# A change to a kernel

A Trainium2 kernel in raw Bass. Each change is traced through the code before it is run; then its result is given, and at the end why.

## The inputs

From the reference program:

~~~python
D_MODEL = 1024
BATCH = 1
SEQ = 512
DEPTH = 2
N_META = 16
EPS = 1e-6
A_HEADS = 4
A_WIDTH = D_MODEL
A_HEAD_DIM = A_WIDTH // A_HEADS
A_CHUNK = 64
B_WIDTH = D_MODEL
B_BLOCKS = 8
B_BLOCK_DIM = B_WIDTH // B_BLOCKS
B_CONV = 4
LRU_C = 8.0
C_HEADS = D_MODEL // 128
C_QK_DIM = D_MODEL // (2 * C_HEADS)
C_V_DIM = 2 * C_QK_DIM
ROT_DIM = C_QK_DIM // 4
ROPE_THETA = 500000.0
Q_BLOCK = 128
D_FF = 4 * D_MODEL
N_AB = (DEPTH + 1) // 2
N_C = DEPTH // 2
AB_SPLITS = [A_WIDTH, A_WIDTH, A_WIDTH, A_WIDTH, A_HEADS, A_HEADS, B_WIDTH, B_WIDTH]
AB_IN = sum(AB_SPLITS)
C_SPLITS = [C_HEADS * 2 * C_QK_DIM, C_HEADS * 2 * C_QK_DIM, C_HEADS * C_V_DIM]
C_IN = sum(C_SPLITS)
HEAD_DIM = 64
N_EVEN = (DEPTH + 1) // 2
N_ODD = DEPTH // 2
NORM_EPS = 1e-6
D_FF_2 = ((8 * D_MODEL // 3 + 255) // 256) * 256
POOL_WINDOWS = (2, 4, 8, 16)
POOL_GROUPS = len(POOL_WINDOWS)
POOL_WIDTH = D_MODEL // 4
POOL_GC = POOL_WIDTH // POOL_GROUPS
ATTN_Q_HEADS = (3 * D_MODEL // 4) // HEAD_DIM
def setup_inputs(seed=0):
    out = dict(first_inputs(seed))
    for name, value in second_inputs(seed + 1).items():
        if name != "x":
            out[name + "_2"] = value
    return out
def setup_inputs(seed=0):
    import zlib
    import numpy as np
    out = dict(_drawn_inputs(seed))
    spreads = {}
    factors = {'lru_b_r': 64.0,
     'lru_b_i': 52.262,
     'ev_sink_2': 8.0,
     'cv_dw_b_2': 6.577,
     'cv_ln_g_2': 4.577,
     'cv_ln_b_2': 26.56,
     'ssm_conv_b_2': 3.775,
     'ssm_D_2': 10.31,
     'ssm_norm_w_2': 5.222}
    for name, (base, spread) in spreads.items():
        noise = np.random.default_rng([zlib.crc32(name.encode()), seed]).standard_normal(out[name].shape)
        drawn = base * np.exp(spread * noise) if base else spread * noise
        out[name] = jnp.asarray(drawn.astype(out[name].dtype))
    for name, factor in factors.items():
        out[name] = (out[name] * factor).astype(out[name].dtype)
    return out
~~~

## The kernel

This version passes the check below. Parts that the changes do not touch are left out, as marked.

~~~python
import math
from contextlib import ExitStack
import numpy as np
import concourse.bass as bass
from concourse import mybir
P = 128
D = 1024
DT = D // P
META = 16
SEQ = 512
T1 = META + SEQ
T2 = SEQ
A_HEADS, A_DIM = 4, 256
# ... lines 14 to 23 left out
HD = 64
# ... lines 25 to 28 left out
SSM_HEADS, SSM_GROUPS = 16, 4
# ... lines 30 to 63 left out
N_CHUNKS = CHUNKS["end"]
VEC = {}
def _vecs():
# ... lines 67 to 74 left out
    VEC["end"] = n
# ... lines 76 to 85 left out
def build(nc, xT, weights, vecs, mats, lru_w, pool_w, rope1, rope2, pool_inv, out):
    f32, f32r = mybir.dt.float32, mybir.dt.float32r
    ALU, ACT, AX = mybir.AluOpType, mybir.ActivationFunctionType, mybir.AxisListType
    tt, stt, ts = nc.vector.tensor_tensor, nc.vector.scalar_tensor_tensor, nc.vector.tensor_scalar
    mm = nc.tensor.matmul
    ctx = ExitStack()
    with ctx:
        def sb(name, shape, dt=f32):
            return ctx.enter_context(nc.sbuf_tensor(name, shape, dt))
        def sem(name):
            return ctx.enter_context(nc.semaphore(name))
        H = sb("resid", [P, DT, T1])
        x_at = nc.sbuf_base
        XH, XL = sb("x_hi", [P, DT, T1], f32r), sb("x_lo", [P, DT, T1], f32r)
        y_at = nc.sbuf_base
        YH, YL = sb("y_hi", [P, DT, T1], f32r), sb("y_lo", [P, DT, T1], f32r)
        XA = nc.alloc_sbuf_tensor_at("x_space", [P, 2 * DT * T1], f32, offset=x_at)
        YA = nc.alloc_sbuf_tensor_at("y_space", [P, 2 * DT * T1], f32, offset=y_at)
        RAW = sb("w_raw", [P, 4, DT * P])
        WH, WL = sb("w_hi", [P, 2, DT * P], f32r), sb("w_lo", [P, 2, DT * P], f32r)
        ident = sb("ident", [P, P])
        MATS = sb("mats", [P, 8, P])
        mask_ge, mask_le, rot1, rot2 = (MATS[:, i, :] for i in range(4))
        dup = [MATS[:, 4 + i, :] for i in range(2)]
        rot_dup = [MATS[:, 6 + i, :] for i in range(2)]
        ones = sb("ones", [P, P])
        V = sb("vecs_sb", [P, VEC["end"]])
        PW = sb("pool_w_sb", [P, 2, P])
        ROPE = sb("rope_sb", [P, 2, T1])
        SM = sb("small", [P, 64])
# ... lines 116 to 122 stand in the diff
        RES = nc.alloc_sbuf_tensor_at("w_resident", [P, 10, DT * P], f32r, offset=ar_at + 4 * 8 * T1)
        RES_A = nc.alloc_sbuf_tensor_at("w_resident_a", [P, 4, DT * P], f32r, offset=ar_at)
        RES_B = nc.alloc_sbuf_tensor_at("w_resident_b", [P, 6, DT * P], f32r, offset=ar_at + 4 * 16 * T1)
        SELB = sb("head_select", [P, 32], mybir.dt.bfloat16)
        mask_gb = sb("mask_ge_bf16", [P, P], mybir.dt.bfloat16)
        def area(at, tiles, width=T1):
            return AR[:, at * T1:at * T1 + tiles * width].rearrange("p (f t) -> p f t", t=width)
        G = ctx.enter_context(nc.psum_tensor("psum", [P, 8, 512], f32))
        GF = G[:, :, :].rearrange("p b n -> p (b n)")
        SCR = area(29, 6)
        SQ = [SCR[:, i, :] for i in range(2)]
        VAR, DEV = SCR[:, 4, 0:T2], SCR[:, 5, 0:T2]
        HSQ = [area(23 + i, 1)[:, 0, :] for i in range(4)]
        HROOT = [area(19 + i, 1)[:, 0, :] for i in range(4)]
        EPS_COL = SM[:, 60:61]
# ... lines 138 to 149 left out
        half_done, prep_squared, term_ready, added_up = (sem(k) for k in (
            "half_done", "prep_squared", "term_ready", "added_up"))
        x_high, x_low, final_tile, updated = sem("x_high"), sem("x_low"), sem("final_tile"), sem("updated")
        hn_sq, hn_pair, hn_sum, hn_dev = (sem(k) for k in ("hn_sq", "hn_pair", "hn_sum", "hn_dev"))
        sq_in, sum_in, var_in, std_in = sem("sq_in"), sem("sum_in"), sem("var_in"), sem("std_in")
        h_ready, h_high, h_low = sem("h_ready"), sem("h_high"), sem("h_low")
        silu_done = sem("silu_done")
        ones_ready = sem("ones_ready")
# ... lines 158 to 164 stand in the diff
            "e_pool", "e_pm", "e_dup", "e_kd", "e_rot", "e_rope", "e_vt", "e_vc", "e_mask", "e_s", "e_mx", "e_e", "e_sk",
            "e_pt", "e_ptc", "e_ptd", "e_pv", "e_o", "e_ot", "inv_loaded",
            "o_dt", "o_ab", "o_tr", "o_ft", "o_xe", "o_cv", "o_si", "o_xt", "o_xc", "o_cb", "o_cc", "o_xs", "o_of", "o_oe", "o_bc",
            "o_gp", "o_w", "o_m", "o_y", "o_yd", "o_z", "o_g", "o_gc", "o_mu", "o_xm", "o_sl")}
        block = ctx.enter_context(nc.Block())
        def is1(n):
            return n < CHUNKS["c_out"]
# ... lines 172 to 180 left out
        def fours(eng, count, step, peel=False, start=0):
            full = count // 4
            looped = full - 1 if peel else full
# ... lines 184 to 196 left out
            for i in range(looped, full):
                for c in range(4):
                    step(i, c)
            for c in range(count - 4 * full):
                step(full, c)
# ... lines 202 to 204 left out
        CLOSING = {"final": ("mlp1_down3", 8), "f0p": ("ffn0_down2", 6), "evenp": ("e_out", 8), "f1p": ("ffn1_down2", 6),
# ... lines 206 to 248 left out
        def split_high(act, n, i, c):
            act.wait_ge(raw_loaded[(n + c) % 4], 16 * (i + (n + c) // 4 + 1))
            at = n + 4 * i + c if isinstance(i, int) else None
            if at in FREE_AT:
                act.wait_ge(tile_done, FREE_AT[at])
# ... lines 254 to 256 left out
            nc.scalar.activation(weight_parts(n, i, c)[0][:, 0:w], RAW[:, (n + c) % 4, 0:w], ACT.Copy).then_inc(high_ready, 1)
        def pool_stream(pool, begin, end):
            def one(n, i, c):
# ... lines 260 to 264 left out
                nc.gpsimd.tensor_tensor(wl[:, 0:w], RAW[:, (n + c) % 4, 0:w], wh[:, 0:w], ALU.subtract).then_inc(low_ready, 1)
            at = begin
            for a, b in ALONE:
                a, b = max(a, at), min(b, end)
                if a < b:
# ... lines 270 to 272 left out
                    at = b
            fours(pool, end - at, lambda i, c: one(at, i, c))
        def product(pe, n, count, hi, lo, kt=8, start=0, follow=False, parts=None):
# ... lines 276 to 280 left out
            def step(i, c, waits=False):
# ... lines 282 to 287 left out
                for k in range(kt):
                    if waits:
                        pe.wait_ge(h_low, parts + k + 1)
# ... lines 291 to 314 left out
        def take_scaled(dve, n, count, dst, offset=0):
# ... lines 316 to 321 left out
        def take_scaled_add(dve, n, count, dst, w):
            def step(i, c):
# ... lines 324 to 326 left out
                tt(toks(t, n), acc(n, c), toks(RS[:, 0:w], n), ALU.mult).then_inc(psum_free, 1)
# ... lines 328 to 330 left out
        def split_act(act, name, his, w, start=0):
            for f, hi in enumerate(his, start):
                tmp = SCR[:, 2 + f % 2, 0:w]
                act.wait_ge(h_ready, READY_AT[name] + f + 1)
                nc.scalar.activation(hi, tmp, ACT.Copy).then_inc(h_high, 1)
# ... lines 336 to 343 left out
        at = ready = 0
# ... lines 345 to 358 left out
        CLOSES = list(CLOSING)
# ... lines 360 to 381 left out
        def high_part(act, name, f, w):
            r = resid(not wide(name))[f]
            nc.scalar.activation(parts_of(name)[0][:, f, 0:w], r, ACT.Copy, scale=prep_gain(name, f)).then_inc(x_high, 1)
        def low_part(dve, name, f, w):
# ... lines 386 to 388 left out
            stt(lo[:, f, 0:w], r, prep_gain(name, f), hi[:, f, 0:w], ALU.mult, ALU.subtract).then_inc(x_low, 1)
# ... lines 390 to 408 left out
        def root_dve(dve, name, w, scale=1.0):
# ... lines 410 to 414 left out
            nc.vector.reciprocal(RCOL[:, 0:n], SCOL[:, 0:n]).then_inc(root_ready, 1)
        def scale_act(act, name, w, func):
            act.wait_ge(spread, SUMS.index(name) + 1)
            nc.scalar.activation(RS[:, 0:w], GF[:, 3072:3072 + w], func).then_inc(scale_ready, 1)
# ... lines 419 to 466 left out
        def first_tiles(pe, name, n, more=None):
# ... lines 468 to 472 left out
            def passes(c, k):
                o = acc(n, c)
                parts = o.shape[1]
# ... lines 476 to 503 left out
        def first_dve(dve, name, n):
# ... lines 505 to 507 left out
            else:
                k = WIDE_SUMS.index(name)
                dve.wait_ge(wide_summed, 16 * (k + 1))
                ts(VAR, G[:, 4, :], 1.0 / D, EPS, ALU.mult, ALU.add).then_inc(wide_mean, 1)
# ... lines 512 to 542 left out
        BY_POOL = {name: [] if name == "final" else list(range(6)) if name in AFTER else list(range(8, 16))
                   for name in CLOSES}
        def count_of(name, m, by_pool):
            at = sum(len(BY_POOL[k]) if by_pool else 16 - len(BY_POOL[k]) for k in CLOSES[:CLOSES.index(name)])
# ... lines 547 to 583 left out
        def close_act(act, name, src):
# ... lines 585 to 597 left out
            def part(m):
# ... lines 599 to 602 left out
                nc.scalar.activation(XH[:, f, c], r[f][:, c], ACT.Copy, scale=prep_gain(nxt, f)).then_inc(x_high, 1)
# ... lines 604 to 631 left out
        def close_dve(dve, name, finish, y, g, scale):
# ... lines 633 to 653 left out
            def root(h):
                dve.wait_ge(dev_ready, sum_at(name, h) + 1)
                nc.vector.reciprocal(RCOL[:, 2 * h:2 * h + 2], SCOL[:, 2 * h:2 * h + 2]).then_inc(root_ready, 1)
            def update(m):
# ... lines 658 to 662 left out
                if y is None:
                    stt(r[f][:, c], r[f][:, c], g[f], ps, ALU.mult, ALU.mult).then_inc(updated, 1)
                    dve.drain()
                    return
                if m in BY_POOL[name]:
# ... lines 668 to 670 left out
                    stt(SCR[:, 2, half(i % 2)], y[:, f, c], g[f], ps, ALU.mult, ALU.mult).then_inc(term_ready, 1)
# ... lines 672 to 677 left out
            def low(m):
# ... lines 679 to 682 left out
                stt(XL[:, f, c], r[f][:, c], prep_gain(nxt, f), XH[:, f, c], ALU.mult, ALU.subtract).then_inc(x_low, 1)
# ... lines 684 to 750 left out
        def mlp_dve(dve, l):
# ... lines 752 to 754 left out
            for p, f in enumerate(FF1_PARTS):
                n, s = CHUNKS[f"mlp{l}_up{p}"], SPLIT_AT[f"mlp{l}_{p}"][0]
                def step(i, c):
                    dve.wait_ge(tile_done, 4 * i + n + c + 1)
                    ps = acc(n, c)
                    ts(toks(SCR[:, 2 + c % 2, 0:w], n), ps, 0.0, None, ALU.max).then_inc(psum_free, 1)
# ... lines 761 to 764 left out
                    tt(YL[:, 4 * i + c, 0:w], SCR[:, c % 2, 0:w], YH[:, 4 * i + c, 0:w], ALU.subtract).then_inc(h_low, 1)
# ... lines 766 to 796 left out
        def ffn_act(act, i):
            first_act(act, f"f{i}", CHUNKS[f"ffn{i}_up0"])
            for p, f in enumerate(FF2_PARTS):
                n = CHUNKS[f"ffn{i}_up{p}"]
                def work(j, c):
# ... lines 802 to 805 left out
                    else:
                        nc.scalar.activation(YH[:, 2 * j + c // 2, 0:T2], SCR[:, c // 2, 0:T2],
                                             ACT.Copy).then_inc(h_high, 1)
# ... lines 809 to 818 left out
        def ffn_dve(dve, i):
            first_dve(dve, f"f{i}", CHUNKS[f"ffn{i}_up0"])
            for p, f in enumerate(FF2_PARTS):
                n, (s, _) = CHUNKS[f"ffn{i}_up{p}"], SPLIT_AT[f"ffn{i}_{p}"]
                u = i * sum(FF2_PARTS) + sum(FF2_PARTS[:p])
                def step(j, c):
# ... lines 825 to 827 left out
                    if c % 2 == 0:
                        tt(SCR[:, 2 + c // 2, 0:T2], acc(n, c)[:, 0, :], RS[:, 0:T2], ALU.mult).then_inc(psum_free, 1)
# ... lines 830 to 834 left out
                    tt(YL[:, 2 * j + c // 2, 0:T2], SCR[:, c // 2, 0:T2], YH[:, 2 * j + c // 2, 0:T2],
                       ALU.subtract).then_inc(h_low, 1)
# ... lines 837 to 875 left out
        MQ, MK = area(11, 8), area(0, 8)
        def lru_act(act):
            nc.scalar.activation(SM[:, 8:16], V[:, VEC["lam"]:VEC["lam"] + 8], ACT.Abs)
            act.drain()
            nc.scalar.activation(SM[:, 16:24], SM[:, 8:16], ACT.Exp, scale=-1.0).then_inc(st["lru_sp"], 1)
# ... lines 881 to 888 left out
            for f in range(DT):
# ... lines 890 to 893 left out
                nc.scalar.activation(IG, GF[:, 3072:3072 + T1], ACT.Sigmoid,
                                     bias=vec("b_i", f)).then_inc(st["lru_sg"], 1)
                act.drain()
                nc.scalar.activation(AE, RG, ACT.Exp, scale=DECAY[:, f:f + 1])
                nc.scalar.activation(TH, RG, ACT.Tanh, scale=DECAY[:, f:f + 1]).then_inc(st["lru_ex"], 1)
                nc.scalar.activation(SM[:, 62:63], ones[:, 0:1], ACT.Sqrt)
                act.wait_ge(st["lru_v"], f + 1)
                nc.scalar.activation(VV, UU, ACT.Sqrt, scale=-1.0).then_inc(st["lru_sq"], 1)
                split_high(act, CHUNKS["qk"] + 2, f // 2, 2 * (f % 2))
                act.wait_ge(h_ready, READY_AT["lru"] + f + 1)
                nc.scalar.activation(XH[:, f, :], SCR[:, 2 + f % 2, :], ACT.Copy).then_inc(h_high, 1)
# ... lines 905 to 922 left out
        def lru_dve(dve):
# ... lines 924 to 930 left out
            tt(SM[:, 8:16], SM[:, 8:16], SM[:, 24:32], ALU.add)
            dve.drain()
            ts(DECAY, SM[:, 8:16], -LRU_C, None, ALU.mult).then_inc(st["lru_sp"], 1)
            def conv(f):
                out = XC[:, f % 2, :]
                ts(out, XB[:, f, 0:T1], vec("conv_w", f), vec("conv_b", f), ALU.mult, ALU.add)
                for j in range(1, CONV1):
                    dve.drain()
                    last = stt(out, XB[:, f, j:j + T1], vec("conv_w", 8 * j + f), out, ALU.mult, ALU.add)
# ... lines 940 to 942 left out
            def projected(f, c):
                n = CHUNKS["qk"] + 2 * f + c
                dve.wait_ge(tile_done, n + 1)
                tt(toks((MQ, MK)[c][:, f, :], n), acc(n, 0), toks(RS[:, :], n), ALU.mult).then_inc(psum_free, 1)
            for f in range(DT):
# ... lines 948 to 954 left out
                stt(UU, UU, 1.0, TH, ALU.add, ALU.mult).then_inc(st["lru_v"], 1)
# ... lines 956 to 968 left out
                tt(XL[:, f, :], SCR[:, 2 + f % 2, :], XH[:, f, :], ALU.subtract).then_inc(h_low, 1)
                projected(f, 1)
        def tail(j):
            return min(P, T1 - P * j)
        N_TT = (T1 + P - 1) // P
        QA, KA, VF = area(0, 8), area(8, 8), area(26, 8)
        VT = AR[:, 16 * T1:16 * T1 + 4 * D].rearrange("p (j m) -> p j m", m=D)
        VT_META = AR[:, 24 * T1:24 * T1 + D]
        VW = A_DIM + 1
        MVT = AR[:, 19 * T1:19 * T1 + 4 * A_HEADS * VW].rearrange("p (j h m) -> p j h m", h=A_HEADS, m=VW)
        MVT_REST = AR[:, 8 * T1:8 * T1 + A_HEADS * VW].rearrange("p (h m) -> p h m", m=VW)
# ... lines 980 to 991 stand in the diff
        def v_rows(h, j):
            return MVT[:, j, h, :] if j < 4 else MVT_REST[0:META, h, :]
        def mlstm_pe(pe):
            product(pe, CHUNKS["gif"], 1, YH, YL, follow=True)
            def turned(f):
                pe.wait_ge(psum_free, CHUNKS["v"] + f + 1 + 4)
                if f >= 2:
                    pe.wait_ge(st["ml_vc"], f - 1)
                bank = 2048 + 1024 * (f % 2)
                last = None
                for j in range(N_TT):
                    last = nc.tensor.transpose(GF[0:tail(j), bank + P * j:bank + P * j + P],
                                               MV[f % 2][:, P * j:P * j + tail(j)], ident[:, :])
                last.then_inc(st["ml_vt"], 1)
# ... lines 1006 to 1011 left out
            pe.wait_ge(st["ml_m"], 1)
            pe.wait_ge(st["ml_em"], 1)
            pe.wait_ge(st["ml_vc"], DT - 2)
            last = None
            for j in range(N_TT):
                for c, row in enumerate((GI, EMR)):
                    last = nc.tensor.transpose(G[0:tail(j), 7, 64 + 8 * j + 4 * c:64 + 8 * j + 4 * c + 4],
# ... lines 1019 to 1064 stand in the diff
            scores(0)
            pe.wait_ge(st["ml_col"], 1)
            turned(DT - 1)
            pe.wait_ge(st["ml_vc"], DT)
            for n in range(N_UNITS):
                if n + 2 < N_UNITS:
                    spread_rows(n + 2)
                if n + 1 < N_UNITS:
# ... lines 1073 to 1097 left out
            product(pe, CHUNKS["out_mlstm"], 8, YH, YL, parts=SPLIT_AT["mh"][0])
        def mlstm_act(act):
# ... lines 1100 to 1103 left out
            nc.scalar.activation(FE, FE, ACT.Exp, scale=-1.0).then_inc(st["ml_abs"], 1)
            def turned(f):
                bank = 2048 + 1024 * (f % 2)
                cols = slice(P * (f % 2), P * (f % 2) + P)
                act.wait_ge(st["ml_vt"], f + 1)
                nc.scalar.activation(MVT[:, :, f // 2, cols],
                                     GF[:, bank:bank + 512].rearrange("p (j m) -> p j m", m=P), ACT.Copy)
                nc.scalar.activation(MVT_REST[0:META, f // 2, cols], GF[0:META, bank + 512:bank + 640],
                                     ACT.Copy).then_inc(st["ml_vc"], 1)
            for f in range(DT):
                if f == DT - 1:
                    act.wait_ge(st["ml_m"], 1)
                    nc.scalar.activation(EMR, RL, ACT.Exp).then_inc(st["ml_em"], 1)
                act_idle(act, CHUNKS["v"] + f, 1)
                if 0 < f < DT - 1:
                    turned(f - 1)
# ... lines 1120 to 1141 stand in the diff
            decays(1)
            for n in range(N_UNITS):
                if n + 2 < N_UNITS:
                    decays(n + 2)
                scaled(n)
            def gate_square(f):
                act.wait_ge(st["ml_gate"], f + 1)
                if f >= 4:
                    act.wait_ge(hn_sum, (f - 4) // 2 + 1)
                nc.scalar.activation(HSQ[f % 4], MQ[:, f, :], ACT.Square).then_inc(hn_sq, 1)
            def head_root(h):
                act.wait_ge(hn_sum, h + 1)
                bank = 2048 + 1024 * (h % 2)
                nc.scalar.activation(HROOT[h], GF[:, bank:bank + T1], ACT.Sqrt, bias=EPS_COL,
                                     scale=1.0 / A_DIM).then_inc(hn_dev, 1)
            for f in range(DT):
                split_high(act, CHUNKS["o"] + 2, 0, f)
                act.wait_ge(psum_free, CHUNKS["o"] + f + 1 + 4)
                nc.scalar.activation(MK[:, f, :], MK[:, f, :], ACT.Sigmoid).then_inc(st["ml_og"], 1)
# ... lines 1161 to 1165 left out
            for f in range(DT):
                split_high(act, CHUNKS["out_lru"] + 2, 0, f)
                act.wait_ge(h_ready, READY_AT["mh"] + f + 1)
                nc.scalar.activation(YH[:, f, :], SCR[:, 2 + f % 2, :], ACT.Copy).then_inc(h_high, 1)
# ... lines 1170 to 1172 left out
        def mlstm_dve(dve):
            n, rows = CHUNKS["gif"], slice(F_ROW, F_ROW + A_HEADS)
            dve.drain()
            dve.wait_ge(tile_done, n + 1)
            tt(toks(GX, 0), acc(n, 0)[rows, :, :], toks(RS[rows, :], 0), ALU.mult)
            tt(toks(GI, 0), acc(n, 0)[0:A_HEADS, :, :], toks(RS[0:A_HEADS, :], 0), ALU.mult).then_inc(psum_free, 1)
            dve.drain()
            ts(GX, GX, V[rows, VEC["f_bias"]:VEC["f_bias"] + 1], None, ALU.add).then_inc(st["ml_gx"], 1)
            ts(GI, GI, vec("i_bias", 0, A_HEADS), None, ALU.add)
            nc.vector.memset(MVT[:, :, :, A_DIM:VW], 1.0)
            nc.vector.memset(MVT_REST[0:META, :, A_DIM:VW], 1.0)
# ... lines 1184 to 1189 stand in the diff
                    dve.wait_ge(st["ml_vt"], f - 1)
                dve.wait_ge(tile_done, c + 1)
                tt(toks(MV[f % 2], 0), acc(c, 0), toks(RS[:, :], 0), ALU.mult).then_inc(psum_free, 1)
            dve.wait_ge(st["ml_abs"], 1)
            dve.drain()
            log1p(dve, FL, FE, FZ, FW, value)
            stt(FL, GX, 0.0, FL, ALU.min, ALU.subtract)
            dve.drain()
            nc.vector.tensor_tensor_scan(FB, ones[rows, 0:1].broadcast_to([A_HEADS, T1]), FL, 0.0, ALU.mult, ALU.add)
            dve.drain()
            nc.vector.tensor_copy(RBS, FB)
            dve.drain()
            value(2)
            tt(GI, GI, RBS, ALU.subtract)
            dve.drain()
# ... lines 1205 to 1214 stand in the diff
            nc.vector.tensor_copy(ACOL[:, 0:w], G[:, 7, 64:64 + w])
# ... lines 1216 to 1252 stand in the diff
                if n + 1 < N_UNITS:
                    weighted(n + 1)
                shares(n)
                if n:
                    taken(n - 1)
            taken(N_UNITS - 1)
            def gate(f):
                dve.wait_ge(st["ml_og"], f + 1)
                dve.drain()
                tt(MQ[:, f, :], MQ[:, f, :], MK[:, f, :], ALU.mult).then_inc(st["ml_gate"], 1)
# ... lines 1263 to 1266 left out
            def head_share(h):
                dve.wait_ge(hn_dev, h + 1)
                nc.vector.reciprocal(HROOT[h], HROOT[h])
            n = CHUNKS["o"]
            for f in range(DT):
                dve.wait_ge(tile_done, n + f + 1)
                tt(toks(MK[:, f, :], n), acc(n, f), toks(RS[:, :], n), ALU.mult).then_inc(psum_free, 1)
# ... lines 1274 to 1282 left out
            def normed(f):
                dve.drain()
                stt(SCR[:, 2 + f % 2, :], MQ[:, f, :], gains("mlstm_norm", 0)[f], HROOT[f // 2], ALU.mult,
                    ALU.mult).then_inc(h_ready, 1)
            def normed_low(f):
                dve.wait_ge(h_high, SPLIT_AT["mh"][0] + f + 1)
                tt(YL[:, f, :], SCR[:, 2 + f % 2, :], YH[:, f, :], ALU.subtract).then_inc(h_low, 1)
# ... lines 1290 to 1301 left out
        ROT_W = [area(34, 1)[:, 0, :], ACC[:, :]]
# ... lines 1303 to 1306 left out
        NEGM = [SM[:, 44 + 2 * i:46 + 2 * i] for i in range(2)]
        SUM0, SUM1 = C_SUM[:, 0:32], [C_SUM[:, 32 + i:33 + i] for i in range(2)]
        QT = T2 // P
        C_UNITS = [(h, i) for h in range(C_HEADS) for i in range(QT)]
        T_BANK, O_BANK = 6, 7
        C_SS, C_DEV, C_ROOT = (COL[:, 32 * i:32 * i + 32] for i in range(3))
# ... lines 1313 to 1328 left out
        def score_view(n, c):
            parts = score_parts(n, c)
# ... lines 1331 to 1349 left out
        def values_pe(pe, f):
# ... lines 1351 to 1355 left out
            nc.tensor.transpose(G[0:META, O_BANK, 0:P], VF[:, f, 0:META], ident[:, :]).then_inc(st["c_vt"], 1)
        def values_act(act, f):
# ... lines 1358 to 1360 left out
            nc.scalar.activation(VT_META[0:META, P * f:P * f + P], G[0:META, O_BANK, 0:P],
                                 ACT.Copy).then_inc(st["c_vc"], 1)
        def diff_pe(pe):
# ... lines 1364 to 1378 left out
            def scores(n):
# ... lines 1380 to 1389 left out
                for c in range(2):
                    bank, k0, _ = score_parts(n, c)[-1]
# ... lines 1392 to 1406 left out
            for n, (h, i) in enumerate(C_UNITS):
# ... lines 1408 to 1421 left out
                if i == 3:
                    pe.wait_ge(st["c_ptc"], transposed(n) - 1)
                    nc.tensor.transpose(G[0:META, T_BANK, 384:512], e[:, 0:META], ident[:, :]).then_inc(st["c_pt"], 1)
# ... lines 1425 to 1436 left out
        def diff_act(act):
# ... lines 1438 to 1446 left out
            nc.scalar.activation(SM[:, 52:54], SM[:, 50:52], ACT.Exp).then_inc(st["c_lex"], 1)
            def exponents(n):
# ... lines 1449 to 1452 left out
                for c, (e, total) in enumerate(((E0[n % 2], SUM0[:, n:n + 1]), (E1[n % 2], SUM1[n % 2]))):
                    s = score_view(n, c)
                    last = nc.scalar.activation(e[:, 0:w].rearrange("p (a t) -> p a t", a=s.shape[1]), s, ACT.Exp,
                                                bias=NEGM[n % 2][:, c:c + 1], accum_out=total)
# ... lines 1457 to 1465 left out
            for n, (h, i) in enumerate(C_UNITS):
# ... lines 1467 to 1476 left out
                nc.scalar.activation(PT_META[:, P * i:P * i + P], G[0:META, T_BANK, 384:512],
                                     ACT.Copy).then_inc(st["c_ptc"], 1)
# ... lines 1479 to 1484 left out
            def scaled(h):
                for i in range(2):
                    last = nc.scalar.activation(QA[:, h, P * i:P * i + P], QA[:, h, P * i:P * i + P], ACT.Copy,
                                                scale=C_ROOT[:, QT * h + i:QT * h + i + 1])
                last.then_inc(st["c_onl"], 1)
            scaled(0)
            for h in range(C_HEADS):
# ... lines 1492 to 1494 left out
                nc.scalar.activation(YH[:, h, 0:T2], G[:, h % 4, :], ACT.Copy, scale=GAIN_C).then_inc(h_high, 1)
            tail_act(act, CHUNKS["c_out"], "mlp1", resid(True), T2, True)
        def diff_dve(dve):
# ... lines 1498 to 1502 left out
            nc.vector.reduce_sum(SM[:, 50:52], lp, AX.X).then_inc(st["c_lam"], 1)
# ... lines 1504 to 1555 left out
            stt(C_DEV, C_SS, 1.0 / C_V, SUM0, ALU.mult, ALU.add).then_inc(st["c_dev"], 1)
# ... lines 1557 to 1560 left out
            def scaled(h):
                o = QA[:, h, 2 * P:4 * P].rearrange("p (j m) -> p j m", m=P)
                r = C_ROOT[:, QT * h + 2:QT * h + 4].rearrange("p (j m) -> p j m", m=1)
                tt(o, o, r.broadcast_to([P, 2, P]), ALU.mult).then_inc(st["c_onh"], 1)
            scaled(0)
            for h in range(C_HEADS):
# ... lines 1567 to 1569 left out
                stt(YL[:, h, 0:T2], G[:, h % 4, :], GAIN_C, YH[:, h, 0:T2], ALU.mult, ALU.subtract).then_inc(h_low, 1)
# ... lines 1571 to 1586 left out
        E_NEG, E_SUM, E_SINK, E_REC = (AR[:, 33 * T1 + 16 + 48 * i:33 * T1 + 64 + 48 * i] for i in range(4))
# ... lines 1588 to 1708 left out
        def even_act(act):
# ... lines 1710 to 1712 left out
            for f in range(2):
                act_idle(act, CHUNKS["ev"] + f, 1)
                for i in range(2):
                    act.wait_ge(st["e_dup"], 2 * f + i + 1)
                    nc.scalar.activation(KD[:, 2 * f + i, 0:T2], G[:, 4 + i, :], ACT.Copy).then_inc(st["e_kd"], 1)
            for f in range(6):
                act_idle(act, CHUNKS["eq"] + f, 1)
                if f < 2:
                    act.wait_ge(st["e_vt"], f + 1)
                    nc.scalar.activation(EVT[:, :, P * f:P * f + P],
                                         G[:, 6 + f, :].rearrange("p (j m) -> p j m", m=P), ACT.Copy).then_inc(st["e_vc"], 1)
            def exponents(u):
# ... lines 1725 to 1729 left out
                for c in range(2):
                    at = 2 * u + c
                    last = nc.scalar.activation(EP[u % 2][:, c, 0:w], G[:, score_bank(u) + c, 0:w], ACT.Exp,
                                                bias=E_NEG[:, at:at + 1], scale=HD ** -0.5, accum_out=E_SUM[:, at:at + 1])
# ... lines 1734 to 1739 left out
            def pair_high(p):
                act.wait_ge(st["e_ot"], p + 1)
                nc.scalar.activation(YH[:, 2 + p, 0:T2], G[:, 6 + p % 2, :], ACT.Copy).then_inc(h_high, 1)
            split_act(act, "e_pool", [YH[:, f, 0:T2] for f in range(2)], T2)
            exponents(0)
            for u, (p, n) in enumerate(E_UNITS):
# ... lines 1746 to 1748 left out
                if n in (0, 3):
                    act.wait_ge(st["e_pt"], u + 1)
                    nc.scalar.activation(EPT[u % 2][:, :, 0:w], G[:, 4:6, 0:w], ACT.Copy).then_inc(st["e_ptc"], 1)
# ... lines 1752 to 1755 left out
        def even_dve(dve):
# ... lines 1757 to 1759 left out
            nc.vector.tensor_copy(mask_gb[:, :], mask_ge).then_inc(st["e_mask"], 1)
# ... lines 1761 to 1813 left out
            def pair_out(p):
# ... lines 1815 to 1823 left out
                tt(EO[p % 2].rearrange("p (u m) -> p u m", m=HD), G[:, 6 + p % 2, :].rearrange("p (u m) -> p u m", m=HD),
                   E_REC[:, cols].rearrange("p (u a) -> p u a", a=1).broadcast_to([P, 8, HD]), ALU.mult).then_inc(st["e_o"], 1)
# ... lines 1826 to 1861 left out
        NDH = 2 * SSM_HEADS
        DTC, DTE, DTZ, DTW = (columns(128 * i, 4, NDH) for i in range(4))
        LDT, SE, COLB = (columns(512 + 128 * i, 4, NDH) for i in range(3))
# ... lines 1865 to 1888 left out
        def odd_taps(step):
# ... lines 1890 to 1892 left out
            at = 32 + 4 * min(z, 4) + 3 * max(z - 4, 0)
# ... lines 1894 to 2032 left out
        def odd_act(act):
# ... lines 2034 to 2047 left out
            for c in range(16):
# ... lines 2049 to 2065 left out
                nc.scalar.activation(conv_sum(c), STG[:, c % 2, 0:T2], ACT.Identity, bias=vec("sconv_b", c),
                                     scale=vec("sconv_w", c)).then_inc(st["o_ft"], 1)
# ... lines 2068 to 2093 left out
            def decays(h):
# ... lines 2095 to 2098 left out
                for a in range(2):
                    for j in range(NB):
                        last = nc.scalar.activation(w[:, a, j, :], G[:, 2 * (h % 2) + a, P * j:P * j + P], ACT.Exp,
                                                    bias=COLB[:, j, SSM_HEADS * a + h:SSM_HEADS * a + h + 1])
# ... lines 2103 to 2136 left out
        def odd_dve(dve):
# ... lines 2138 to 2162 left out
            def rates(c):
                dve.drain()
                if c == 2:
                    dve.wait_ge(st["o_tr"], 1)
                    bias = V[:, VEC["dt_bias"]:VEC["dt_bias"] + NDH].rearrange("p (a b) -> p a b", a=1)
# ... lines 2168 to 2334 left out
        def _(sp):
# ... lines 2336 to 2350 left out
        def _(pool):
            at = 0
            for name in CLOSES[1:]:
                end = min(CHUNKS[CLOSING[name][0]] + 11, N_CHUNKS)
                pool_stream(pool, at, end)
                close_pool(pool, name)
                at = end
        @block.scalar
        def _(act):
# ... lines 2360 to 2381 left out
        def _(dve):
# ... lines 2383 to 2405 left out
        def _(pe):
# ... lines 2407 to 2418 left out
def _chunks(w, k0, kt, columns):
# ... lines 2420 to 2426 left out
    full = np.zeros((DT * P, nt * P), w.dtype)
    full[0:kt * P, 0:m] = part
    return full.reshape(DT, P, nt, P).transpose(2, 1, 0, 3).reshape(nt, P, DT * P)
def pack_weights(x):
# ... lines 2431 to 2444 left out
    for l in range(2):
        at = 0
# ... lines 2447 to 2454 left out
    for i in range(4):
        g, u, d = (x[f"ffn_w_{s}_2"][i // 2, i % 2] for s in ("gate", "up", "down"))
        at = 0
# ... lines 2458 to 2556 left out
~~~

## The check

Each version is built for the chip and then run in the instruction-level simulator with its race detector on. The run must end, and the outputs must be finite and agree with the reference within bounds. A version can fail by a data race, a semaphore race, a deadlock, NaN or inf, wrong values, a read of memory that it has not written, or a refusal by the build. The simulator fills memory that was never written with NaN and refuses most reads of bytes that still belong to an earlier tile.

## Change 1, to the kernel above

~~~diff
--- before.py
+++ after.py
@@ -116,7 +116,10 @@
         ident_b, mask_b = sb("ident_bf16", [P, P], mybir.dt.bfloat16), sb("mask_bf16", [P, P], mybir.dt.bfloat16)
         C_SUM = sb("c_sums", [P, 34])
         COL = sb("columns", [P, 144])
-        RS, ACC = sb("scale", [P, T1]), sb("square_sum", [P, T1])
+        RS = sb("scale", [P, T1])
+        acc_at = nc.sbuf_base
+        ACC = sb("square_sum", [P, T1])
+        NPART = nc.alloc_sbuf_tensor_at("norm_parts", [P, 2, T1], mybir.dt.bfloat16, offset=acc_at)
         ar_at = nc.sbuf_base
         AR = sb("arena", [P, 35 * T1])
         SRB = nc.alloc_sbuf_tensor_at("sum_rows", [P, T2], mybir.dt.bfloat16, offset=ar_at + 4 * 28 * T1)
@@ -158,7 +161,7 @@
         out_done = sem("out_done")
         st = {k: sem(k) for k in (
             "lru_w", "lru_sp", "lru_xc", "lru_ps", "lru_sg", "lru_ex", "lru_v", "lru_sq", "lru_h", "lru_ge",
-            "ml_gate", "ml_abs", "ml_m", "ml_em", "ml_tr", "ml_col", "ml_vt", "ml_vc", "ml_bc", "ml_bk",
+            "ml_gate", "ml_abs", "ml_m", "ml_em", "ml_np", "ml_tr", "ml_col", "ml_vt", "ml_vc", "ml_bc", "ml_bk",
             "ml_s", "ml_o", "ml_d", "ml_p", "ml_pv", "ml_h", "ml_gx", "ml_rc", "ml_og",
             "c_lam", "c_lex", "c_mask", "c_rot", "c_rope", "c_vt", "c_vc", "c_s", "c_mx", "c_e", "c_pd", "c_pt",
             "c_ptc", "c_pv", "c_o", "c_ss", "c_dev", "c_sq", "c_root", "c_onl", "c_onh", "c_ot",
@@ -980,12 +983,16 @@
         MV = [area(27 + i, 1)[:, 0, :] for i in range(2)]
         GI, RE, RBS, RL, EMR = (area(i, 1)[0:A_HEADS, 0, :] for i in (29, 31, 34, 10, 33))
         GX, FE, FZ, FW, FL, FB = (area(i, 1)[F_ROW:F_ROW + A_HEADS, 0, :] for i in (30, 31, 32, 33, 10, 34))
-        NMR = ACC[0:A_HEADS, :]
+        NRES = area(30, 1)[0:A_HEADS, 0, :]
         ACOL = SM[:, 0:8 * N_TT]
         DM, PM = ([area(a + i, 1)[:, 0, 0:512] for i in range(2)] for a in (29, 31))
         HO = [AR[:, 33 * T1 + 264 * i:33 * T1 + 264 * i + A_DIM] for i in range(2)]
         FLOOR = [SM[:, 48 + i:49 + i] for i in range(2)]
-        ML_UNITS = [(h, i) for h in range(A_HEADS) for i in (3, 4, 2, 0, 1)]
+        LASTW = META
+        DM_END, PM_END = (AR[:, 10 * T1 + 160 * i:10 * T1 + 160 * i + P + 2 * LASTW] for i in range(2))
+        HO_END = AR[0:LASTW, 34 * T1:34 * T1 + A_DIM]
+        FLOOR_END = SM[0:LASTW, 50:51]
+        ML_UNITS = [(h, i) for h in range(A_HEADS) for i in (2, 3, 0, 1)]
         N_UNITS = len(ML_UNITS)
         def decay_col(h, j, r=P):
             return ACOL[0:r, 8 * j + h:8 * j + h + 1]
@@ -1019,46 +1026,65 @@
                                                row[:, P * j:P * j + tail(j)], ident[0:A_HEADS, 0:A_HEADS])
             last.then_inc(st["ml_tr"], 1)
             turned(DT - 2)
+            def queries(i):
+                return P + LASTW if i == 3 else P
             def spread_rows(n):
                 h, i = ML_UNITS[n]
-                w = tail(i)
+                w = queries(i)
                 if n >= 2:
                     pe.wait_ge(st["ml_d"], n - 1)
+                one = SELB[0:96, h:h + 1].broadcast_to([96, P])
                 for c in ([0, w] if i else [w]):
-                    mm(G[:, 2 + n % 2, c:c + w], ident[0:A_HEADS, h:h + 1].broadcast_to([A_HEADS, P]),
-                       NMR[:, P * i:P * i + w], start=True, stop=(c == 0))
-                mm(G[:, 2 + n % 2, w:2 * w], ident_b[:, :], mask_gb[:, 0:w], start=False,
-                   stop=True).then_inc(st["ml_bc"], 1)
+                    mm(G[:, 2 + n % 2, c:c + w], one, NPART[0:96, 0, P * i:P * i + w], start=True, stop=(c == 0 and i > 0))
+                last = mm(G[:, 2 + n % 2, w:w + P], ident_b[:, :], mask_gb[:, :], start=False, stop=True)
+                if i == 3:
+                    mm(G[:, 2 + n % 2, 2 * w:2 * w + LASTW], one, NPART[0:96, 0, SEQ:T1], start=True, stop=False)
+                    last = mm(G[:, 2 + n % 2, 2 * w:2 * w + LASTW], ident_b[:, :], mask_gb[:, 0:LASTW], start=False, stop=True)
+                last.then_inc(st["ml_bc"], 1)
             def scores(n):
                 h, i = ML_UNITS[n]
-                w = tail(i)
+                w = queries(i)
                 if n >= 2:
                     pe.wait_ge(st["ml_p"], n - 1)
                 for j in range(i + 1):
-                    r = tail(j)
+                    at = G[:, 7, 0:w] if j == 3 else G[:, n % 2, w * j:w * j + w]
                     for e in range(2):
-                        last = mm(G[0:r, n % 2, w * j:w * j + w], MK[:, 2 * h + e, P * j:P * j + r],
-                                  MQ[:, 2 * h + e, P * i:P * i + w], start=(e == 0), stop=(e == 1))
+                        last = mm(at, MK[:, 2 * h + e, P * j:P * j + P], MQ[:, 2 * h + e, P * i:P * i + w],
+                                  start=(e == 0), stop=(e == 1))
+                if i == 3:
+                    for e in range(2):
+                        last = mm(G[0:LASTW, 7, w:w + LASTW], MK[:, 2 * h + e, SEQ:T1],
+                                  MQ[:, 2 * h + e, SEQ:T1], start=(e == 0), stop=(e == 1))
                 last.then_inc(st["ml_s"], 1)
             def values(n):
                 h, i = ML_UNITS[n]
-                w = tail(i)
+                w = queries(i)
                 pe.wait_ge(st["ml_p"], n + 1)
                 if n >= 2:
                     pe.wait_ge(st["ml_o"], n - 1)
                 for j in range(i + 1):
-                    last = mm(G[0:w, 4 + n % 2, 0:VW], PM[n % 2][0:tail(j), w * j:w * j + w], v_rows(h, j),
-                              start=(j == 0), stop=(j == i))
+                    p = PM_END[:, 0:w] if j == 3 else PM[n % 2][:, w * j:w * j + w]
+                    last = mm(G[:, 4 + n % 2, 0:VW], p[:, 0:P], v_rows(h, j), start=(j == 0), stop=(j == i))
+                if i == 3:
+                    for j in range(4):
+                        p = PM_END[:, 0:w] if j == 3 else PM[n % 2][:, w * j:w * j + w]
+                        mm(G[0:LASTW, 7, 0:VW], p[:, P:w], v_rows(h, j), start=(j == 0), stop=False)
+                    last = mm(G[0:LASTW, 7, 0:VW], PM_END[0:LASTW, w:w + LASTW], v_rows(h, 4), start=False, stop=True)
                 last.then_inc(st["ml_pv"], 1)
             def back(n):
-                w = tail(ML_UNITS[n][1])
+                i = ML_UNITS[n][1]
                 pe.wait_ge(st["ml_o"], n + 1)
-                if n >= 2:
-                    pe.wait_ge(st["ml_h"], n - 1)
+                if n:
+                    pe.wait_ge(st["ml_h"], n)
                 for e in range(2):
-                    last = nc.tensor.transpose(G[:, 6 + n % 2, P * e:P * e + w], HO[n % 2][0:w, P * e:P * e + P],
-                                               ident[0:w, 0:w])
+                    last = nc.tensor.transpose(G[:, 6, P * e:P * e + P], HO[n % 2][:, P * e:P * e + P],
+                                               ident[:, :])
+                if i == 3:
+                    for e in range(2):
+                        last = nc.tensor.transpose(G[:, 6, 264 + LASTW * e:264 + LASTW * e + LASTW],
+                                                   HO_END[:, P * e:P * e + P], ident[0:LASTW, 0:LASTW])
                 last.then_inc(st["ml_bk"], 1)
+            pe.wait_ge(st["ml_np"], 1)
             pe.wait_ge(psum_free, CHUNKS["v"] + 8 + 4)
             spread_rows(0)
             spread_rows(1)
@@ -1120,22 +1146,28 @@
             turned(DT - 2)
             def decays(n):
                 h, i = ML_UNITS[n]
-                w = tail(i)
+                w = P + LASTW if i == 3 else P
+                bc = G[:, 2 + n % 2, :]
                 act.wait_ge(st["ml_bc"], n + 1)
                 if n >= 2:
                     act.wait_ge(st["ml_p"], n - 1)
                 for j in range(i):
-                    nc.scalar.activation(DM[n % 2][:, w * j:w * j + w], G[:, 2 + n % 2, 0:w], ACT.Exp,
-                                         bias=decay_col(h, j))
-                nc.scalar.activation(DM[n % 2][0:w, w * i:w * i + w], G[0:w, 2 + n % 2, w:2 * w], ACT.Exp,
-                                     bias=decay_col(h, i, w)).then_inc(st["ml_d"], 1)
+                    nc.scalar.activation(DM[n % 2][:, w * j:w * j + w], bc[:, 0:w], ACT.Exp, bias=decay_col(h, j))
+                own = DM_END[:, 0:w] if i == 3 else DM[n % 2][:, w * i:w * i + w]
+                last = nc.scalar.activation(own, bc[:, w:2 * w], ACT.Exp, bias=decay_col(h, i))
+                if i == 3:
+                    last = nc.scalar.activation(DM_END[0:LASTW, w:w + LASTW], bc[0:LASTW, 2 * w:2 * w + LASTW], ACT.Exp,
+                                                bias=decay_col(h, 4, LASTW))
+                last.then_inc(st["ml_d"], 1)
             def scaled(n):
-                w = tail(ML_UNITS[n][1])
+                i = ML_UNITS[n][1]
                 act.wait_ge(st["ml_rc"], n + 1)
                 if n >= 2:
                     act.wait_ge(st["ml_bk"], n - 1)
-                nc.scalar.activation(HO[n % 2][0:w, :], G[0:w, 4 + n % 2, 0:A_DIM], ACT.Copy,
-                                     scale=FLOOR[n % 2][0:w, :]).then_inc(st["ml_o"], 1)
+                last = nc.scalar.activation(HO[n % 2], G[:, 4 + n % 2, 0:A_DIM], ACT.Copy, scale=FLOOR[n % 2])
+                if i == 3:
+                    last = nc.scalar.activation(HO_END, G[0:LASTW, 7, 0:A_DIM], ACT.Copy, scale=FLOOR_END)
+                last.then_inc(st["ml_o"], 1)
             act.wait_ge(st["ml_col"], 1)
             decays(0)
             turned(DT - 1)
@@ -1184,6 +1216,10 @@
             nc.vector.memset(EPS_COL, EPS)
             nc.vector.tensor_copy(ident_b[:, :], ident[:, :])
             nc.vector.tensor_copy(mask_gb[:, :], mask_ge)
+            nc.vector.memset(NPART[:, 0, :], 0.0)
+            tt(SM[0:96, 52:56], ident[0:96, 0:A_HEADS], ident[0:96, 32:32 + A_HEADS], ALU.add)
+            dve.drain()
+            tt(SELB[0:96, 0:A_HEADS], SM[0:96, 52:56], ident[0:96, 64:64 + A_HEADS], ALU.add)
             def value(f):
                 c = CHUNKS["v"] + f
                 if f >= 2:
@@ -1205,10 +1241,21 @@
             nc.vector.tensor_tensor_scan(RE, GI, GI, 0.0, ALU.max, ALU.max)
             dve.drain()
             tt(RL, RBS, RE, ALU.add)
-            ts(NMR, RE, -1.0, None, ALU.mult)
+            ts(NPART[0:A_HEADS, 0, :], RE, -1.0, None, ALU.mult)
             dve.drain()
             ts(RL, RL, -1.0, 88.0, ALU.mult, ALU.min).then_inc(st["ml_m"], 1)
-            for f in range(3, DT):
+            stt(NRES, RE, -1.0, NPART[0:A_HEADS, 0, :], ALU.mult, ALU.subtract)
+            value(3)
+            dve.drain()
+            nc.vector.tensor_copy(NPART[0:A_HEADS, 1, :], NRES)
+            nc.vector.tensor_copy(NPART[32:32 + A_HEADS, 0, :], NRES)
+            value(4)
+            dve.drain()
+            tt(NRES, NRES, NPART[0:A_HEADS, 1, :], ALU.subtract)
+            value(5)
+            dve.drain()
+            nc.vector.tensor_copy(NPART[64:64 + A_HEADS, 0, :], NRES).then_inc(st["ml_np"], 1)
+            for f in range(6, DT):
                 value(f)
             dve.wait_ge(st["ml_tr"], 1)
             w = 8 * (N_TT - 1)
@@ -1216,37 +1263,45 @@
             nc.vector.tensor_copy(ACOL[0:META, w:w + 8], G[0:META, 7, 64 + w:72 + w]).then_inc(st["ml_col"], 1)
             def weighted(n):
                 h, i = ML_UNITS[n]
-                w, full = tail(i), min(i + 1, 4)
+                w, full = (P + LASTW, 3) if i == 3 else (P, i + 1)
                 dve.wait_ge(st["ml_d"], n + 1)
                 dve.wait_ge(st["ml_s"], n + 1)
                 if n >= 2:
                     dve.wait_ge(st["ml_pv"], n - 1)
                 last = stt(PM[n % 2][:, 0:w * full], G[:, n % 2, 0:w * full], A_DIM ** -0.5, DM[n % 2][:, 0:w * full],
                            ALU.mult, ALU.mult)
-                if i == 4:
-                    last = stt(PM[n % 2][0:w, 4 * w:5 * w], G[0:w, n % 2, 4 * w:5 * w], A_DIM ** -0.5,
-                               DM[n % 2][0:w, 4 * w:5 * w], ALU.mult, ALU.mult)
+                if i == 3:
+                    end = G[:, 7, 0:w + LASTW]
+                    stt(PM_END[:, 0:w], end[:, 0:w], A_DIM ** -0.5, DM_END[:, 0:w], ALU.mult, ALU.mult)
+                    last = stt(PM_END[0:LASTW, w:w + LASTW], end[0:LASTW, w:w + LASTW], A_DIM ** -0.5,
+                               DM_END[0:LASTW, w:w + LASTW], ALU.mult, ALU.mult)
                 last.then_inc(st["ml_p"], 1)
             def shares(n):
                 h, i = ML_UNITS[n]
-                w = tail(i)
                 dve.wait_ge(st["ml_pv"], n + 1)
                 if n >= 2:
                     dve.wait_ge(st["ml_o"], n - 1)
-                total = G[0:w, 4 + n % 2, A_DIM:VW]
-                ts(FLOOR[n % 2][0:w, :], total, -1.0, None, ALU.mult)
-                dve.drain()
-                stt(FLOOR[n % 2][0:w, :], total, ACOL[0:w, 8 * i + 4 + h:8 * i + 5 + h], FLOOR[n % 2][0:w, :],
-                    ALU.max, ALU.max)
-                dve.drain()
-                nc.vector.reciprocal(FLOOR[n % 2][0:w, :], FLOOR[n % 2][0:w, :]).then_inc(st["ml_rc"], 1)
+                parts = [(FLOOR[n % 2], G[:, 4 + n % 2, A_DIM:VW], ACOL[:, 8 * i + 4 + h:8 * i + 5 + h])]
+                if i == 3:
+                    parts.append((FLOOR_END, G[0:LASTW, 7, A_DIM:VW], ACOL[0:LASTW, 36 + h:37 + h]))
+                for out, total, _ in parts:
+                    ts(out, total, -1.0, None, ALU.mult)
+                dve.drain()
+                for out, total, floor in parts:
+                    stt(out, total, floor, out, ALU.max, ALU.max)
+                dve.drain()
+                for out, _, _ in parts:
+                    last = nc.vector.reciprocal(out, out)
+                last.then_inc(st["ml_rc"], 1)
             def taken(n):
                 h, i = ML_UNITS[n]
-                w = tail(i)
                 dve.wait_ge(st["ml_bk"], n + 1)
-                nc.vector.tensor_copy(MQ[:, 2 * h:2 * h + 2, P * i:P * i + w],
-                                      G[:, 6 + n % 2, 0:2 * P].rearrange("p (e t) -> p e t", e=2)[:, :, 0:w]
-                                      ).then_inc(st["ml_h"], 1)
+                last = nc.vector.tensor_copy(MQ[:, 2 * h:2 * h + 2, P * i:P * i + P],
+                                             G[:, 6, 0:A_DIM].rearrange("p (e t) -> p e t", e=2))
+                if i == 3:
+                    last = nc.vector.tensor_copy(MQ[:, 2 * h:2 * h + 2, SEQ:T1],
+                                                 G[:, 6, 264:264 + 2 * LASTW].rearrange("p (e t) -> p e t", e=2))
+                last.then_inc(st["ml_h"], 1)
             dve.drain()
             weighted(0)
             for n in range(N_UNITS):
~~~

### Trace

1. The diff, in order.
 - Allocations: `RS`, then `acc_at`, `ACC`, and `NPART` (bf16 [P,2,T1]) over `ACC`.
 - Semaphores: adds `ml_np`.
 - Definitions: `NMR` goes and `NRES` (arena 30, rows 0:4) comes. Adds `DM_END`/`PM_END` (arena 10), `HO_END` (arena 34) and `FLOOR_END` (`SM` column 50). Units go from 20 to 16, order (2, 3, 0, 1).
 - PE: `spread_rows` uses bf16 (banks 2, 3). `scores` uses banks 0, 1 and 7, `values` 4, 5 and 7, `back` 6 only. New `ml_np` wait.
 - ACT: `decays` and `scaled` gain a 16-token tail for i = 3.
 - DVE: zeroing of `NPART`, `SELB` built through `SM[0:96, 52:56]`, a three-part split with `value(3..5)` interleaved, then `weighted`, `shares`, `taken`.

2. Does `NPART` fit `ACC`? 2·528·2 = 2112 bytes, and `ACC` is 528·4 = 2112. `acc_at` is taken just before `ACC`, as `x_at` is before `XH`. The arena follows, so nothing spills and no SBUF is added.

3. Are the selector and the parts fully written? `memset(NPART[:, 0, :], 0.0)` covers all 128 rows. `SM[0:96, 52:56]` is the sum of identity columns h and 32+h. After a drain, `SELB` adds column 64+h, so column h has ones at rows h, 32+h and 64+h. The matmul reads rows 0:96 of each, both bf16, with K = 96. All inputs of the two adds start at partition 0.

4. Is the split correct? The high part is bf16(−RE). After a drain `NRES = -RE - high`. After `value(3)` and another drain, `NRES` rounds into plane 1 rows 0:4 and plane 0 rows 32:36. After a further drain plane 1 is subtracted, and after `value(5)` and a drain the rest goes to rows 64:68 with `then_inc(ml_np)`. Plane 1 is read only on rows 0:4, which were written. Three bf16 parts carry about 24 bits, so the PE sum restores fp32 closely. The Trainium skill's VectorE page warns that a same-engine read-after-write is not safe by program order; a drain stands before each dependent read.

5. Does interleaving `value(3..5)` block anything? `value(4)` waits `ml_vt >= 3`, that is `turned(2)`, which needs only earlier `psum_free` and `ml_vc`. `ml_m` is still incremented before `value(3)`. PE meets `ml_np` after `turned(DT - 2)`, which waits for `value(6)`'s `psum_free`; DVE raises `ml_np` before `value(6)`. No cycle. All of 0..7 run once: 0–2 before, 3–5 inline, 6–7 in the loop.

6. Are the arena rows free? `MVT_REST` ends at 8·T1+1028, below 10·T1, and `MQ` starts at 11·T1. `RL` and `FL` were in arena 10. ACT reads `RL` for `EMR` with `ml_em` on that read and writes `DM_END` only after its `ml_col` wait, which follows `ml_em` through `ml_tr`, and DVE writes `PM_END` only after `ml_d`, raised later on ACT. The two ranges are columns 0:160 and 160:320. `NRES` shares arena 30 with `DM[1]`, which ACT fills after `ml_col`, past the last `NRES` read. `HO_END` covers `RBS`, finished by the `RL` sum. `HO[1]` ends at column 520 of arena 33, so it does not reach 34.

7. Spread for i = 3: n = 1, 5, 9, 13, always bank 3, w = 144. Writes go to 0:144, 144:288 (start), mask added to 144:272, then 288:304 (start, then mask). Does a later start erase the earlier columns? The Trainium skill's PSUM page says `first_mm` clears bits, not data, and each mask matmul follows its own start. Columns 272:288 are queries 512..527 against keys 384..511, all causal, so no mask is due. The stopping matmul misses them, but that page says `last_mm` has no observable effect on hardware. i = 0 writes only 128:256, and `decays` reads only that.

8. Scores and values for i = 3. Bank 1 holds 3·144 = 432 columns, within 512. Bank 7 holds 0:144, and 144:160 on 16 rows. `weighted` reads exactly those. `values` forms rows 384..511 in bank 5, then overwrites bank 7 columns 0:257 after `ml_p >= n+1`. Its sum runs over `v_rows(h, 0..3)` with columns 128:144 and `v_rows(h, 4)` with 16 rows. Token 512+ is therefore complete, and column 256 is its total.

9. Bank 7, single-buffered: who still holds it? At n = 1, `scores(0)` (i = 2) stays in bank 0. PE waits `ml_col` before `turned(7)`, and `ml_vc >= 8` before the loop, so the DVE and ACT reads of bank 7 are over before `scores(1)`. At n = 5, `scores(5)` comes after `values(3)`, which waits `ml_o >= 2`. That is `scaled(1)`, which follows `shares(1)` by `ml_rc`. This uses the visible head of the loop, where `scores(n + 1)` is guarded; the rest of the body is left out. DVE and ACT reads in unit 1 are ordered by `ml_rc`.

10. Bank 6, now single: `back(n)` waits `ml_h >= n`, meaning `taken(n-1)`. Can that lock? `taken(n-1)` runs in DVE trip n after `weighted(n+1)` and `shares(n)`, which need `scores(n+1)` and `values(n)`. If `back(n)` follows `values(n)`, or comes a trip later, both are already issued. `taken(n-1)` also needs `back(n-1)`, which is earlier. First trip: `back(0)` waits for no `ml_h`. Last: `taken(15)` follows `back(15)`. ACT's `scaled(n)` needs `ml_rc >= n+1`, which `shares(n)` raises, and of `ml_bk` only `n-1`.

11. The reuse counts. `DM_END` and `PM_END` recur every four units, while `ml_p >= n-1` and `ml_pv >= n-1` guard distance two. `FLOOR_END` is covered by `ml_o >= n-1`, and `HO_END` by `ml_bk >= n-1`. `ACOL[0:16, 36+h]` is 8·4+4+h, the floor of tile 4, and `decay_col(h, 4, 16)` is 32+h. `FLOOR_END` at column 50 clears 48, 49 and 52:56.

12. The tail's return: `back` writes 264:280 and 280:296 of bank 6, past 0:256. `taken` views 264:296 as two groups of 16 into `MQ[..., 512:528]`. Identity 16×16 fits the 16-row `HO_END`. `scores` of that unit read those queries before. Operands are legal: one PSUM tensor per DVE op, no PSUM on Pool.

13. Left open: `SELB`'s other writer and readers are left out. Were it filled once at the start for a later layer, the four new columns would spoil it unless their values are the same. `even_dve` rebuilds `mask_gb`, which this phase also fills, so shared constants are refilled per phase at least there; the printed lines show no early fill of `SELB`. `ACC`'s earlier readers are left out too; `RS`, the finished scale, is already used by the `gif` copy before the memset.

14. Weighing: no fault follows from the printed lines. The riskiest new access is `scores(5)` on bank 7, closed by `values(3)`'s `pe.wait_ge(st["ml_o"], n - 1)`. The residual risk is in unseen uses of `SELB`, `ACC` and unit counts. The forecast is a pass.

Verdict before the run: it passes the check (chance of passing: 80 in 100).

### Result

The version passed the check. It also gave the right result on a Trainium2 chip.

## Why change 1 passed

A near version failed with a data race:

~~~text
PsumBankConflict: PSUM bank conflict (core 0): Activation READ(psum) and the earlier PE WRITE(psum) both use PSUM bank 2, partitions 0-31, and nothing orders them: the earlier instruction is PE instruction #2071 and engine Activation is only synchronized with PE instructions through #2060.
Prior Instruction I-13692 :  PE Matmult out=[dt.float32@psum_set+1328:[[4096, 128], [1, 144]]] in=[dt.float32@arena_set+6720:[[18480, 128], [1, 144]], dt.float32@arena_set+912:[[18480, 128], [1, 128]]] start_tensor_calc=False stop_tensor_calc=True tile_size=(128, 128) tile_position=(0, 0) 
[cut]
~~~

From that version to this one (the hunks that bear on the fault; 2 others are left out):

~~~diff
--- before.py
+++ after.py
@@ -993,6 +993,5 @@
         HO_END = AR[0:LASTW, 34 * T1:34 * T1 + A_DIM]
         FLOOR_END = SM[0:LASTW, 50:51]
-        END_AT = 2 * P + 3 * LASTW
-        ML_UNITS = [(h, i) for h in range(A_HEADS) for i in (3, 2, 0, 1)]
+        ML_UNITS = [(h, i) for h in range(A_HEADS) for i in (2, 3, 0, 1)]
         N_UNITS = len(ML_UNITS)
         def decay_col(h, j, r=P):
@@ -1049,5 +1048,5 @@
                     pe.wait_ge(st["ml_p"], n - 1)
                 for j in range(i + 1):
-                    at = G[:, 2 + n % 2, END_AT:END_AT + w] if j == 3 else G[:, n % 2, w * j:w * j + w]
+                    at = G[:, 7, 0:w] if j == 3 else G[:, n % 2, w * j:w * j + w]
                     for e in range(2):
                         last = mm(at, MK[:, 2 * h + e, P * j:P * j + P], MQ[:, 2 * h + e, P * i:P * i + w],
@@ -1055,5 +1054,5 @@
                 if i == 3:
                     for e in range(2):
-                        last = mm(G[0:LASTW, 2 + n % 2, END_AT + w:END_AT + w + LASTW], MK[:, 2 * h + e, SEQ:T1],
+                        last = mm(G[0:LASTW, 7, w:w + LASTW], MK[:, 2 * h + e, SEQ:T1],
                                   MQ[:, 2 * h + e, SEQ:T1], start=(e == 0), stop=(e == 1))
                 last.then_inc(st["ml_s"], 1)
@@ -1273,5 +1272,5 @@
                            ALU.mult, ALU.mult)
                 if i == 3:
-                    end = G[:, 2 + n % 2, END_AT:END_AT + w + LASTW]
+                    end = G[:, 7, 0:w + LASTW]
                     stt(PM_END[:, 0:w], end[:, 0:w], A_DIM ** -0.5, DM_END[:, 0:w], ALU.mult, ALU.mult)
                     last = stt(PM_END[0:LASTW, w:w + LASTW], end[0:LASTW, w:w + LASTW], A_DIM ** -0.5,
~~~

The change could most easily have broken at the home of the four-block unit's extra scores. Three blocks of 144 columns take 432 of bank 0 or 1, so a fourth does not fit.

The near version put it in `G[:, 2 + n % 2, END_AT:END_AT + w]`, beside the spread rows. The failing matmul writes `psum_set+1328` = 1024 + 304, width 144: bank 2 at `END_AT`. Its operands are arena 912 and 6720, both e = 1, token 384, so it belongs to `scores(0)` with i = 3 first. `decays(0)` likely is the Activation read: it waits only `ml_bc`, raised by `spread_rows(0)` before those scores. By the message nothing orders the pair. Counting one number per matmul, #2060 + 3 (`spread_rows(1)`) + 8 scores = #2071. The Trainium skill's PSUM page decides it: different engines must be kept apart by bank × quadrant, so disjoint columns do not help.

Here `at = G[:, 7, 0:w] if j == 3` keeps those scores off the banks `decays` reads. The order `(2, 3, 0, 1)` keeps `scores(0)`, issued before the `ml_col` wait, out of bank 7. Unit 1 reaches bank 7 after `ml_col` and `ml_vc`; unit 5 follows `values(3)`'s `ml_o >= 2`.

The trace in hindsight. The forecast was right. Step 9 decided it: `scores(0)` stays in bank 0, bank 7's earlier readers are finished by `ml_col` and `ml_vc >= 8`, and `scores(5)` follows `ml_o >= 2`. An omission: steps 7 and 8 recount the columns of the spread rows and of the scores but never ask what orders `decays` against later PE writes to its bank; `spread_rows`'s `ml_d >= n - 1` does, and the near run shows that question mattered. Steps 9 and 10 rested on a left-out loop body and step 13 on unseen uses of `SELB` and `ACC`; the pass settles those doubts for the simulator, and the separate chip run gave the right result.

To carry over. When a matmul output is moved into spare columns of a PSUM bank, list every engine that touches that bank and find the semaphore ordering each one, including the first unit before the loop; disjoint columns do not separate two engines.
